# A change to a kernel

A Trainium2 kernel in Tile. Each change is traced through the code before it is run; then its result is given, and at the end why.

## The inputs

From the reference program:

~~~python
D_MODEL = 1024
BATCH = 1
SEQ = 1024
DEPTH = 1
HEAD_DIM = 64
FOX_HEADS = 8
FOX_WIDTH = FOX_HEADS * HEAD_DIM
DIFF_HEADS = 4
DIFF_QK_DIM = 64
DIFF_V_DIM = 2 * DIFF_QK_DIM
DIFF_WIDTH = DIFF_HEADS * DIFF_V_DIM
MIX_WIDTH = FOX_WIDTH + DIFF_WIDTH
D_FF = ((8 * D_MODEL + 767) // 768) * 256
BLOCK_Q = 128
EPS = 1e-6
NEG_INF = -1e30
SPLIT_SIZES = (
    FOX_WIDTH,
    FOX_WIDTH,
    FOX_WIDTH,
    FOX_HEADS,
    2 * DIFF_HEADS * DIFF_QK_DIM,
    2 * DIFF_HEADS * DIFF_QK_DIM,
    DIFF_WIDTH,
)
IN_WIDTH = sum(SPLIT_SIZES)
MIX_WIDTH_2 = D_MODEL
POOL_WIDTH = MIX_WIDTH_2 // 2
POOL_WINDOWS = (2, 4, 8, 16)
N_POOL_GROUPS = len(POOL_WINDOWS)
POOL_GROUP = POOL_WIDTH // N_POOL_GROUPS
NA_WIDTH = MIX_WIDTH_2 - POOL_WIDTH
NA_HEAD_DIM = 64
NA_HEADS = NA_WIDTH // NA_HEAD_DIM
GRID_W = 64
WIN_ROWS = 8
WIN_COLS = 16
COL_BLOCK = 16
COL_BAND = 2 * WIN_COLS
N_COL_BLOCKS = GRID_W // COL_BLOCK
D_FF_2 = 4 * D_MODEL
IN_WIDTH_2 = POOL_WIDTH + 3 * NA_WIDTH
def setup_inputs(seed=0):
    out = dict(first_inputs(seed))
    for name, value in second_inputs(seed + 1).items():
        if name != "x":
            out[name + "_2"] = value
    return out
def setup_inputs(seed=0):
    import zlib
    import numpy as np
    out = dict(_drawn_inputs(seed))
    spreads = {}
    factors = {'lambda_k1': 3.017,
     'lambda_q2': 3.182,
     'diff_norm_g': 4.685,
     'ffn_norm_g': 4.048,
     'norm_mix_g_2': 4.786,
     'norm_mlp_g_2': 3.349,
     'final_g_2': 2.875}
    for name, (base, spread) in spreads.items():
        noise = np.random.default_rng([zlib.crc32(name.encode()), seed]).standard_normal(out[name].shape)
        drawn = base * np.exp(spread * noise) if base else spread * noise
        out[name] = __import__('jax').numpy.asarray(drawn.astype(out[name].dtype))
    for name, factor in factors.items():
        out[name] = (out[name] * factor).astype(out[name].dtype)
    return out
~~~

## The kernel

This version passes the check below. Parts that the changes do not touch are left out, as marked.

~~~python
from contextlib import ExitStack
import numpy as np
import concourse.bass as bass
import concourse.tile as tile
from concourse import mybir
from concourse.masks import make_identity
from concourse._compat import with_exitstack
F32 = mybir.dt.float32
F32R = mybir.dt.float32r
AF = mybir.ActivationFunctionType
ALU = mybir.AluOpType
PSUM = bass.MemoryType.PSUM
DRAM = bass.MemoryType.DRAM
P = 128
NT = 8
NK = 8
S = 1024
EPS = 1e-6
NEG = -1e30
LAM_INIT = 0.2
BIG = 3.0e38
LAG = 2
# ... lines 23 to 27 left out
def f32(ap):
    return ap.bitcast(F32)
class Weights:
    def __init__(self, k, raw_pool, depth):
        self.k, self.raw_pool, self.depth = k, raw_pool, depth
        self.todo, self.loaded = [], []
        self.pool_low = False
    def add(self, aps):
        self.todo += aps
    def prefetch(self, depth=None):
        while self.todo and len(self.loaded) < (depth or self.depth):
            ap = self.todo.pop(0)
            n = ap.shape[-1]
            raw = self.raw_pool.tile([P, 2112], F32, tag="raw", name="raw")
            self.k.nc.sync.dma_start(raw[:, :n], ap)
            self.loaded.append((raw, n))
    def raw_piece(self):
        self.prefetch(1)
        raw, n = self.loaded.pop(0)
        self.prefetch()
        return raw[:, :n]
    def ring(self, *pools):
        self.slots = [p for p, n in pools for _ in range(n)]
    def get(self):
        self.prefetch(1)
        raw, n = self.loaded.pop(0)
        out, m = [], n // 2
        for k in range(2):
            pool = self.slots.pop(0)
            self.slots.append(pool)
            h = pool.tile([P, max(m, 1024)], F32R, tag="wh", name="wh")
            l = pool.tile([P, max(m, 1024)], F32R, tag="wl", name="wl")
            self.k.split(h[:, :m], l[:, :m], raw[:, k * m:(k + 1) * m], self.pool_low)
            out.append((h[:, :m], l[:, :m]))
        self.prefetch()
        return out
class Kern:
    def __init__(self, tc, ctx, a):
        self.tc, self.nc, self.a = tc, tc.nc, a
        nc = self.nc
        self.const = ctx.enter_context(tc.tile_pool(name="const", bufs=1))
        self.raw = ctx.enter_context(tc.tile_pool(name="rawp", bufs=2))
        self.sm = ctx.enter_context(tc.tile_pool(name="small", bufs=8))
        self.ps = ctx.enter_context(tc.tile_pool(name="ps", bufs=4, space=PSUM))
        self.dram = ctx.enter_context(tc.tile_pool(name="scr", bufs=1, space=DRAM))
        self.ident = self.const.tile([P, P], F32, name="ident")
        make_identity(nc, self.ident)
        self.mhalf = self.const.tile([P, 1], F32, name="mhalf")
        nc.vector.memset(self.mhalf, -0.5)
        self.w = Weights(self, self.raw, 2)
    def one(self):
        return self.ps.tile([P, 512], F32, tag="one", name="one", bufs=8)
    def stat(self, n=1):
        return self.sm.tile([P, n], F32, tag=f"st{n}", name="st")
    def split(self, h, l, src, pool=False):
        self.nc.scalar.activation(h, src, AF.Copy)
        (self.nc.gpsimd if pool else self.nc.vector).tensor_tensor(l, src, f32(h), ALU.subtract)
    def rstd(self, ss, width, pool=False):
        v = self.stat()
        (self.nc.gpsimd if pool else self.nc.vector).tensor_scalar(v, ss, 1.0 / width, EPS, ALU.mult, ALU.add)
        r = self.stat()
        self.nc.gpsimd.tensor_tensor(r, v, self.mhalf, ALU.pow)
        return r
    def rms(self, y, x, g, out=None, width=1024):
        ss = self.stat()
        self.nc.scalar.activation(y, x, AF.Square, accum_out=ss)
        r = self.rstd(ss, width)
        self.nc.vector.scalar_tensor_tensor(y if out is None else out, x, r, g, ALU.mult, ALU.mult)
    def gain(self, pool, i, name):
        g = pool.tile([P, 1024], F32, tag=name, name=name, bufs=1)
        self.nc.sync.dma_start(g, self.a["gains"][i:i + 1, :].partition_broadcast(P))
        return g
    def to_act(self, y, t):
        nc = self.nc
        actH, actL = self.act
        for b in range(2):
            ps = self.one()
            for j in range(4):
                k = 4 * b + j
                nc.tensor.transpose(ps[:, j * P:(j + 1) * P], y[:, k * P:(k + 1) * P], self.ident)
            v = ps.rearrange("p (k t) -> p k t", t=P)
            self.split(actH[:, 4 * b:4 * b + 4, t * P:(t + 1) * P],
                       actL[:, 4 * b:4 * b + 4, t * P:(t + 1) * P], v)
    def act_tiles(self, pool):
        aH = pool.tile([P, NK, S], F32R, name="actH")
        aL = pool.tile([P, NK, S], F32R, name="actL")
        self.act = (aH, aL)
        return aH, aL
    def proj_T(self, ps, w, cols, half, part=None):
        aH, aL = self.act
        n = 0
        for j in range(2):
            wH, wL = (y.rearrange("p (k c) -> p k c", k=4) for y in w[j])
            for w_, ac in ((wH, aH), (wH, aL), (wL, aH)):
                for k in range(4):
                    if part is None or n // 8 == part:
                        self.nc.tensor.matmul(ps, lhsT=w_[:, k, cols:cols + P],
                                              rhs=ac[:, 4 * j + k, half * 512:half * 512 + 512],
                                              start=(n == 0), stop=(n == 23))
                    n += 1
    def proj_tok(self, ps, w, t):
        aH, aL = self.act
        n = 0
        for j in range(2):
            wH, wL = (y.rearrange("p (k c) -> p k c", k=4) for y in w[j])
            for w_, ac in ((wH, aH), (wL, aH), (wH, aL)):
                for k in range(4):
                    self.nc.tensor.matmul(ps, lhsT=ac[:, 4 * j + k, t * P:(t + 1) * P], rhs=w_[:, k, :],
                                          start=(n == 0), stop=(n == 23))
                    n += 1
# ... lines 138 to 157 left out
        def one():
            nonlocal fd, nf
            g, c = fill.pop(0)
            g()
            fd += c
            nf += 1
# ... lines 164 to 199 left out
    def load_qk(self, pool, qd, kd, hd, bufs):
        nc = self.nc
        qh = pool.tile([P, S], F32R, tag="qh", name="qh", bufs=bufs)
        ql = pool.tile([P, S], F32R, tag="ql", name="ql", bufs=bufs)
        khl = pool.tile([P, S], F32R, tag="khl", name="khl", bufs=bufs)
        e = slice(hd * 64, (hd + 1) * 64)
        for j in range(2):
            h = slice(j * 64, (j + 1) * 64)
            nc.sync.dma_start(f32(khl)[h], kd[j, e])
            nc.sync.dma_start(f32(qh)[h], qd[0, e])
            nc.sync.dma_start(f32(ql)[h], qd[1, e])
        return qh, ql, khl
    def load_v(self, pool, vd, c0, n):
        nc = self.nc
        out = []
        kts = 1024 // n
        for j in range(NT // kts):
            v = pool.tile([P, 1024], F32R, tag="v", name="v", bufs=4)
            v = v.rearrange("p (t c) -> p t c", c=n)
            nc.sync.dma_start(f32(v), vd[:, j * kts:(j + 1) * kts, c0:c0 + n])
            out += [v[:, k, :] for k in range(kts)]
        return out
    def transposes(self, pool, pair, g):
        nc = self.nc
        out = []
        for m in range(g + 1):
# ... lines 226 to 233 left out
            ph = pool.tile([P, 512], F32R, tag="pth", name="pth", bufs=4)
            pl = pool.tile([P, 512], F32R, tag="ptl", name="ptl", bufs=4)
# ... lines 236 to 238 left out
    def head_out(self, pool, dst, ps, odd, n, view=None):
        nc = self.nc
        lo, hi = (64, 0) if odd else (0, 64)
        tmp = pool.tile([P, n], F32, tag="htmp", name="htmp", bufs=1)
        nc.scalar.activation(tmp[lo:lo + 64, :], ps[hi:hi + 64, :n], AF.Copy)
        a, b = ps[lo:lo + 64, :n], tmp[lo:lo + 64, :]
        if view:
            a, b = view(a), view(b)
        nc.vector.tensor_tensor(dst, a, b, ALU.add)
    def evac_qk(self, pool, ps, scale):
        nc = self.nc
        h = pool.tile([P, 512], F32R, tag="sh", name="sh")
        l = pool.tile([P, 512], F32R, tag="sl", name="sl")
        nc.scalar.activation(h, ps, AF.Copy, scale=scale)
        nc.vector.scalar_tensor_tensor(l, ps, scale, f32(h), ALU.mult, ALU.subtract)
        return h, l
    def norm_load(self, pool, gi):
        nc = self.nc
        xt, ys = [None] * NT, [None] * NT
        def load(t):
            xt[t] = pool.tile([P, S], F32, tag="e", name="xt", bufs=6)
            nc.sync.dma_start(xt[t], self.a["x"][t * P:(t + 1) * P, :])
        load(0)
        g = pool.tile([P, S], F32, tag="bias", name="gmix")
        nc.sync.dma_start(g, self.a["gains"][gi:gi + 1, :].partition_broadcast(P))
        load(1)
        load(2)
        self.w.prefetch(1)
        def norm(t):
            if t + 3 < NT:
                load(t + 3)
            ys[t] = pool.tile([P, S], F32, tag="b", name="y")
            self.rms(ys[t], xt[t], g)
        return norm, lambda t: self.to_act(ys[t], t)
    def block1_mix(self, enter_x):
        nc, tc, a = self.nc, self.tc, self.a
        mxd = [self.dram.tile([P, S], F32, name=f"mx{i}") for i in range(8)]
        vd = [self.dram.tile([P, NT, 512], F32, name=f"vd{i}") for i in range(4)]
        qd = [self.dram.tile([2, P, S], F32, name=f"q{i}") for i in range(8)]
        kd = [self.dram.tile([2, P, S], F32, name=f"k{i}") for i in range(8)]
        cd = self.dram.tile([8, S], F32, name="cd")
# ... lines 280 to 283 left out
        at_ctx = tc.tile_pool(name="att", bufs=2)
        at = at_ctx.__enter__()
        cT = at.tile([P, NT, 8], F32, name="cT", bufs=1)
        lam = at.tile([P, 1], F32, name="lam", bufs=1)
        tri = at.tile([P, P], F32, name="tri", bufs=1)
        gd = at.tile([P, P], F32, name="gd", bufs=1)
        at2_ctx = tc.tile_pool(name="att2", bufs=2)
        with tc.tile_pool(name="act", bufs=1, side="right") as apool, \
                tc.tile_pool(name="w1", bufs=2, side="right") as wp, \
                tc.tile_pool(name="stage", bufs=2, side="right") as st:
            self.act_tiles(apool)
            with tc.tile_pool(name="w1b", bufs=2, side="right") as wpb:
                self.w.ring((wp, 2), (wpb, 2))
                self.w.depth, self.w.pool_low = 1, True
                norm, trans = self.norm_load(at, 0)
                self.w.pool_low = False
                for t in range(NT):
                    norm(t)
                    if t == 1:
                        w = self.w.get()
                self.w.depth, self.w.pool_low = 2, True
                lf = at.tile([P, NT, 8], F32, name="lf", bufs=1)
                for t in range(NT + LAG):
                    if t < NT:
                        trans(t)
                    if t == 5:
                        w1 = self.w.get()
                        self.w.pool_low = False
                    if t >= LAG:
                        self.proj_v(st, w, vd, 0, t - LAG, lf)
                nc.sync.dma_start(tri, a["tri"])
                nc.sync.dma_start(gd, a["gd"][0:1, :].partition_broadcast(P))
                nc.vector.tensor_scalar(gd, gd, 1.0 - LAM_INIT, None, ALU.mult)
                self.lambda_(at, lam)
                for t in range(NT):
                    self.proj_v(st, w1, vd, 1, t, lf)
                    if t == 1:
                        finish = self.forget(at, lf, cT, cd)
                    if t == 3:
                        w = self.w.get()
# ... lines 324 to 330 left out
            at2 = at2_ctx.__enter__()
            self.w.ring((wp, 2))
            fill, done = [], {("f", 0): 0, ("f", 1): 0}
            for kind, i in self.FILL:
# ... lines 335 to 341 left out
            fox = lambda i: self.fox_pair(at, at2, i, qd[i], kd[i], vd, cd, cT, tri, mxd[i], done["f", i])
            diff = lambda h: self.diff_head(at, at2, h, qd[4 + h], kd[4 + h], vd, gd, lam, mxd[4 + h], done["d", h])
            units = fox(0) + fox(1) + diff(0) + fox(2) + diff(1) + fox(3) + diff(2) + diff(3)
            steps = self.pipeline(units)
# ... lines 346 to 354 left out
    FILL = (("v", 2), ("d", 0), ("f", 2), ("d", 1), ("f", 3), ("v", 3), ("d", 2), ("d", 3))
    def proj_v(self, st, w, vd, pc, t, lf=None):
# ... lines 357 to 360 left out
        vt = st.tile([P, 512], F32R, tag="sh", name="vt")
# ... lines 362 to 370 left out
        if pc == 0:
            nc.vector.tensor_copy(lf[:, t, :], ps[:, 256:264])
    def proj_v_all(self, st, vd, pc):
        w = []
        def f(t):
            if t == 0:
                w.append(self.w.get())
            self.proj_v(st, w[0], vd, pc, t)
        return [(lambda t=t: f(t), 2.6) for t in range(NT)]
    def proj_qk(self, st, qd, kd, i, w=None):
        nc = self.nc
        state = {"w": w}
        def f(qi, half, part):
            if state["w"] is None:
                state["w"] = self.w.get()
            if part == 0:
                state["ps"] = self.one()
            ps = state["ps"]
            self.proj_T(ps, state["w"], qi * P, half, part)
            if part == 2:
                hl = self.evac_qk(st, ps, 0.125 if qi == 0 else 1.0)
                for x in range(2):
                    nc.sync.dma_start((qd, kd)[qi][i][x, :, half * 512:(half + 1) * 512], f32(hl[x]))
        return [(lambda q=q, h=h, p=p: f(q, h, p), 1.73) for q in range(2) for h in range(2) for p in range(3)]
    def lambda_(self, vp, lam):
        nc, a = self.nc, self.a
        lv_ = vp.tile([P, 256], F32, tag="htmp", name="lv", bufs=1)
        lv = lv_.rearrange("p (a b) -> p a b", a=4)
        nc.sync.dma_start(lv_, a["lams"][0:1, :].partition_broadcast(P))
        prod = vp.tile([P, 64], F32, tag="dt1", name="lprod", bufs=1)
# ... lines 401 to 410 left out
    def forget(self, at, lfT, cT, cd):
        nc, a = self.nc, self.a
        mk = lambda nm: at.tile([8, S], F32, tag="e", name=nm, bufs=6)
        lf = mk("lf")
# ... lines 415 to 419 left out
        b = at.tile([8, 1], F32, tag="bf", name="bf", bufs=1)
# ... lines 421 to 438 left out
        def finish():
            ps = self.one()
            for t in range(NT):
                nc.tensor.transpose(ps[:, t * 8:t * 8 + 8], u[:, t * P:(t + 1) * P], self.ident[:8, :8])
            nc.vector.tensor_copy(cT.rearrange("p t h -> p (t h)"), ps[:, :64])
        return finish
    GROUPS = (2, 0, 3, 1)
    @staticmethod
    def pipeline(units, lags=(2, 3, 4)):
        out = []
        n = len(units)
        get = lambda k, j: units[k][j] if 0 <= k < n and len(units[k]) > j else []
        for k in range(-2, n + 5):
            out += get(k + 2, 4)
            s1, s2, s3, s4 = get(k, 0), *(get(k - d, j + 1) for j, d in enumerate(lags))
            h = (len(s1) + 1) // 2
            out += s1[:h] + s2 + s3[:1] + s1[h:] + s4 + s3[1:]
        return out
    def fox_pair(self, at, at2, i, qd, kd, vd, cd, cT, tri, mxd, need):
# ... lines 458 to 460 left out
        def load(hd):
            h = 2 * i + hd
            nc_row = at.tile([P, S], F32, tag="bias", name="negc")
            nc.sync.dma_start(nc_row, cd[h:h + 1, :].partition_broadcast(P))
            st[hd] = self.load_qk(at2, qd, kd, hd, 3) + (self.load_v(at2, vd[i // 2], (h % 4) * P, P), nc_row)
        def scores(u, hd, g, q):
            if u["first"] and hd == 0 and q == 0:
                st["mix"] = at2.tile([P, S], F32, tag="mix", name="mix", bufs=1)
# ... lines 469 to 473 left out
            b = at.tile([P, S], F32, tag="b", name="b")
# ... lines 475 to 477 left out
            e = at.tile([P, S], F32, tag="e", name="e", bufs=6)
# ... lines 479 to 499 left out
                def trans(u=u, g=g):
                    u["pts"] = self.transposes(at2, u["e"], g)
# ... lines 502 to 507 left out
    def diff_head(self, at, at2, h, qd, kd, vd, gd, lam, mxd, need):
# ... lines 509 to 511 left out
        def load():
            st["al"] = at.tile([P, S], F32, tag="bias", name="alibi")
            nc.sync.dma_start(st["al"], self.a["alibi"][:, h, :])
            st["qk"] = [self.load_qk(at2, qd, kd, c, 3) for c in range(2)]
            st["v"] = self.load_v(at2, vd[2 + h // 2], (h % 2) * 256, 256)
        def scores(u, g, q, c):
            if u["first"] and q == 0 and c == 0:
                st["mix"] = at2.tile([P, S], F32, tag="mix", name="mix", bufs=1)
# ... lines 520 to 524 left out
            if c == 0:
                e = at.tile([P, S], F32, tag="e", name="e", bufs=6)
            else:
                e = at.tile([P, S], F32, tag="b", name="e1")
# ... lines 529 to 532 left out
            else:
                e0 = u["e"][q][:, :nk]
                nc.gpsimd.tensor_scalar(e[:, :nk], e[:, :nk], r, lam, ALU.mult, ALU.mult)
                nc.gpsimd.tensor_scalar(e0, e0, u["r"], 1.0, ALU.mult, ALU.mult)
                nc.gpsimd.tensor_tensor(e0, e0, e[:, :nk], ALU.subtract)
        def values(u, g, q):
# ... lines 539 to 547 left out
            t1 = at.tile([P, P], F32, tag="dt1", name="dt1", bufs=1)
            t2 = at.tile([P, P], F32, tag="dt2", name="dt2", bufs=4)
# ... lines 550 to 556 left out
        def turn(u, g):
            tp = self.one()
            for q in range(2):
                nc.tensor.transpose(tp[:, q * P:(q + 1) * P], u["o"][q], self.ident)
            nc.scalar.activation(st["mix"][:, 2 * g * P:(2 * g + 2) * P], tp[:, :256], AF.Copy)
            if g == self.GROUPS[-1]:
                nc.sync.dma_start(mxd, st["mix"])
        for g in self.GROUPS:
            u = {"e": [], "o": [], "first": g == self.GROUPS[0]}
            def trans(u=u, g=g):
                u["pts"] = self.transposes(at2, u["e"], g)
# ... lines 568 to 572 left out
                          [(load, 0.0, need)] if u["first"] else []))
        return units
    def mix_raw(self, mxd, c):
        m = self.raw.tile([P, 2112], F32, tag="raw", name="mixin")
        m = m[:, :2048].rearrange("p (k t) -> p k t", k=2)
        for kk in range(2):
            self.nc.sync.dma_start(m[:, kk, :], mxd[2 * c + kk])
        return m
    def mix_load(self, mxd, c, m=None):
        if m is None:
            m = self.mix_raw(mxd, c)
        mh, ml = self.ahal()
        for kk in range(2):
            self.split(mh[:, kk, :], ml[:, kk, :], m[:, kk, :])
        return mh, ml
    def mix_ops(self, mxd, c):
        return self.mix_load(mxd, c) + (self.w.get(),)
    def w_out(self, x, mxd, cs):
        ops = {}
        def f(c, t):
            if t == 0:
                ops[c] = self.mix_ops(mxd, c)
            self.down(x, [ops[c]], t)
        return [(lambda c=c, t=t: f(c, t), 2.6) for c in cs for t in range(NT)]
    def w_out_early(self, x, mxd, cs, ops, mix0):
        def f(c, t):
            if c == cs[0] and t == 0:
                ops[c] = self.mix_load(mxd, c, m=mix0) + (self.w.get(),)
            elif t == 0:
                ops[c] += (self.w.get(),)
            if c == cs[0]:
                self.nc.sync.dma_start(x[t], self.a["x"][t * P:(t + 1) * P, :])
            if t == 4 and c + 1 not in ops and c != cs[-1]:
                ops[c + 1] = self.mix_load(mxd, c + 1)
            self.down(x, [ops[c]], t)
        return [(lambda c=c, t=t: f(c, t), 2.6) for c in cs for t in range(NT)]
    def ahal(self):
        return (self.ap.tile([P, 2, S], F32R, tag="ah", name="ah"),
                self.ap.tile([P, 2, S], F32R, tag="al", name="al"))
    AHEAD = 4
    def opened(self, es, name, bufs, side="left"):
        return es.enter_context(self.tc.tile_pool(name=name, bufs=bufs, side=side, reuse_waits="tile"))
    def sub(self, out, a, b, pool=True):
        (self.nc.gpsimd if pool else self.nc.vector).tensor_tensor(out, a, b, ALU.subtract)
    def add(self, out, a, b, pool=True):
        (self.nc.gpsimd if pool else self.nc.vector).tensor_tensor(out, a, b, ALU.add)
    def prod(self, ps, pairs, first, last=True):
        n, total = 0, 3 * len(pairs)
        for which in range(3):
            for ah, al, bh, bl in pairs:
                l, r = ((ah, bh), (ah, bl), (al, bh))[which]
                self.nc.tensor.matmul(ps, lhsT=l, rhs=r, start=(first and n == 0), stop=(n == total - 1),
                                      skip_group_check=True)
                n += 1
    def norm_tile(self, pool, x, t, gs, bufs):
        y = pool.tile([P, S], F32, tag="y", name="y", bufs=bufs)
        for g in gs[:-1]:
            self.rms(y, x[t], g, out=x[t])
        self.rms(y, x[t], gs[-1])
        return y
    def last_tile(self, pool, x, right, left, g, final):
        nc = self.nc
        y = pool.tile([P, S], F32, tag="y", name="y", bufs=4)
        v = None
        for c, f in ((512, right), (0, left)):
            f()
            xs = x[:, c:c + 512]
# ... lines 640 to 647 left out
        r = self.stat()
        nc.gpsimd.tensor_tensor(r, v, self.mhalf, ALU.pow)
        nc.scalar.activation(y[:, 512:], x[:, 512:], AF.Copy, scale=r)
        nc.vector.scalar_tensor_tensor(y[:, :512], x[:, :512], r, g[:, :512], ALU.mult, ALU.mult)
        for c, eng in ((0, nc.sync), (512, nc.scalar)):
            eng.dma_start(final[:, c:c + 512], y[:, c:c + 512])
    def turn_split(self, src, name, j):
        ps = self.one()
        for k in range(4):
            self.nc.tensor.transpose(ps[:, k * P:(k + 1) * P], src[:, k * P:(k + 1) * P], self.ident)
        h, l = self.acts[name]
        self.split(h[:, :, j * P:(j + 1) * P], l[:, :, j * P:(j + 1) * P], ps.rearrange("p (k t) -> p k t", t=P))
    def load_raw(self, src):
        t = self.raw.tile([P, 2112], F32, tag="raw", name="raw")[:, :src.shape[-1]]
        self.nc.sync.dma_start(t, src)
        return t
    def w_split(self, u, name, src, pool=False):
        h = self.wr.tile([P, 512], F32R, tag="wh", name="wh", bufs=8)
        l = self.wr.tile([P, 512], F32R, tag="wl", name="wl", bufs=8)
        self.split(h, l, src, pool)
        u[name] = (h, l)
    def w_sums(self, u, raw, pool):
        q = [raw[:, k * 512:(k + 1) * 512] for k in range(4)]
        s3 = pool.tile([P, 512], F32, tag="tq", name="s3", bufs=2)
        self.sub(s3, q[0], q[2])
        self.add(q[2], q[2], q[3])
        self.sub(q[0], q[2], q[0])
        self.sub(q[1], q[1], q[0])
        u["src"] = {"s2": q[0], "s1": q[2], "s3": s3, "a22": q[3], "s4": q[1]}
    def w_rest(self, u, *names):
        for n in names:
            self.w_split(u, n, u["src"][n])
    def wide(self, ps, u, w, act, first):
        (wh, wl), (bh, bl) = u[w], self.acts[act]
        self.prod(ps, [(wh[:, k * P:(k + 1) * P], wl[:, k * P:(k + 1) * P], bh[:, k, :], bl[:, k, :])
                       for k in range(4)], first)
    def wide_users(self, misc, md, n, gated, late):
        nc = self.nc
        where = [(c, p) for c, np_ in enumerate(self.chunks(n)) for p in range(np_)]
        def users(k):
            f = {}
            c, p = where[k]
            def new(q):
                f[q] = misc.tile([P, 512], F32, tag="y", name="f", bufs=6)
                return f[q]
            def store(q):
                late.append(lambda t=f[q]: nc.sync.dma_start(md[c][:, (0, 2, 1, 3)[q], p, :], t))
            def combine(dst, ps, other, neg):
                if neg:
                    nc.vector.tensor_tensor(dst, other, ps, ALU.subtract)
                else:
                    nc.vector.tensor_tensor(dst, ps, other, ALU.add)
            def gate(q, ps, other, neg=False):
                d = new(q)
                if other is not None:
                    combine(d, ps, other, neg)
                    ps = d
                nc.scalar.activation(d, ps, AF.Silu)
            def up(q, ps, other, neg=False):
                if other is None:
                    nc.vector.tensor_tensor(f[q], ps, f[q], ALU.mult)
                else:
                    t = misc.tile([P, 512], F32, tag="tq", name="cu", bufs=2)
                    combine(t, ps, other, neg)
                    nc.vector.tensor_tensor(f[q], t, f[q], ALU.mult)
                store(q)
            def relu(q, ps, other, neg=False):
                d = new(q)
                if other is not None:
                    combine(d, ps, other, neg)
                    ps = d
                nc.scalar.activation(d, ps, AF.Relu)
                nc.scalar.activation(d, d, AF.Square)
                store(q)
# ... lines 722 to 724 left out
    def chunks(n):
        return [min(4, n - k) for k in range(0, n, 4)]
    def ffn(self, x, xd, mxd, wo, close_w, gi, n, gated, wts, wd, md, finish):
        nc, tc = self.nc, self.tc
        E = mybir.EngineType
        L = self.AHEAD
        mixin = self.mix_raw(mxd, 3)
        wraw = self.load_raw(wo)
        close_w()
# ... lines 734 to 736 left out
        slot = lambda: op.tile([P, 4, 512], F32R, tag="o", name="o")
        two = lambda tag: (aB.tile([P, 4, 512], F32R, tag=tag + "h", name=tag + "h"),
                           aB.tile([P, 4, 512], F32R, tag=tag + "l", name=tag + "l"))
# ... lines 740 to 753 left out
        def stores(keep):
            while len(late) > keep:
                late.pop(0)()
        users = self.wide_users(misc, md, n, gated, late)
        G = len(users)
# ... lines 759 to 761 left out
        man.enter_context(tc.manual_schedule(engines={E.Activation, E.DVE, E.Pool, E.SP}))
        def p1(i):
            u = us[i]
            b = u["b"] = self.one()
            self.wide(b, u, "a11", "b11", True)
            u["p1"] = p1p.tile([P, 512], F32, tag="p1", name="p1")
            nc.scalar.activation(u["p1"], b, AF.Copy)
        def p2(i):
            u = us[i]
            self.wide(u["b"], u, "a12", "b21", False)
            u["use"](0, u["b"], None)
        raws = [first(0), first(1)]
        r = [None] * NT
        def scaled(t):
            nc.vector.scalar_tensor_tensor(x[t], x[t], r[t], g, ALU.mult, ALU.mult)
# ... lines 777 to 801 left out
        def sums(j):
            lo, hi = x[j], x[j + 4]
            t2 = misc.tile([P, 512], F32, tag="y", name="t2s", bufs=6)
            self.sub(lo[:, :512], hi[:, :512], lo[:, :512], False)
            self.sub(t2, hi[:, 512:], lo[:, :512], False)
            self.sub(hi[:, :512], hi[:, 512:], hi[:, :512])
            self.sub(lo[:, 512:], t2, lo[:, 512:])
            ts[j] = (("b22", hi[:, 512:]), ("t1", lo[:, :512]), ("t2", t2), ("t3", hi[:, :512]), ("t4", lo[:, 512:]))
        def turn(j):
            for nm, src in ts[j]:
                self.turn_split(src, nm, j)
# ... lines 813 to 832 left out
        raws.append(self.load_raw(wts[1]))
        wc = 4 * 512
        hid = lambda c, q: md[c][:, q].rearrange("p a b -> p (a b)")
        wsrc = lambda c, q, w: wd[c][:, q * w:(q + 1) * w]
        o2, o1, B = [], [], [None] * 4
        def operand(o, raw, part):
            if part == 0:
                o += [flat(slot()), flat(slot())]
            sl = slice(part * 1024, part * 1024 + 1024)
            self.split(o[-2][:, sl], o[-1][:, sl], raw[:, sl])
        for i in range(G):
            u = us[i]
# ... lines 845 to 850 left out
            mk = lambda nm: misc.tile([P, 512], F32, tag=nm, name=nm)
# ... lines 852 to 865 left out
            if not nxt:
                operand(o1, raws.pop(0), 1)
                B[0], B[1] = raws.pop(0), self.load_raw(wsrc(0, 1, wc))
            if nxt:
                stores(0)
# ... lines 871 to 893 left out
            if ahead:
                p2(i + L)
            if i == G - 4:
                t = self.raw.tile([P, 2112], F32, tag="raw", name="raw")[:, :wc]
                raws += [t, self.load_raw(wts[i + 2])]
                nc.sync.dma_start(t, wsrc(0, 2, wc))
            elif i + 2 < G:
                raws.append(self.load_raw(wts[i + 2]))
            if i == G - 3:
                raws.append(self.load_raw(hid(0, 0)))
            elif i == G - 2:
                raws.append(self.load_raw(wsrc(0, 0, wc)))
            if nxt:
                stores(1 if ahead else 0)
# ... lines 908 to 915 left out
        mt = lambda: mq.tile([P, 2048], F32, tag="mq", name="mq")
        A = [None] * 4
# ... lines 918 to 929 left out
        r_u = ExitStack()
        u23 = self.opened(r_u, "u23", 1, "right")
        U = u23.tile([P, 4, 512], F32, tag="u3", name="u3")
        for what, q in ((B, 3), (A, 1), (B, 2)):
            what[q] = self.load_to(wq, "wq", wsrc(0, q, wc) if what is B else hid(0, q))
        r2 = ExitStack()
        r2.callback(r_op.close)
# ... lines 937 to 940 left out
    def load_to(self, pool, tag, src):
        t = pool.tile([P, 2048], F32, tag=tag, name=tag)[:, :src.shape[-1]]
        self.nc.sync.dma_start(t, src)
        return t
    def ffn_deep(self, x, U, hid, wsrc, n, slot, mq, wq, ready, finish):
# ... lines 946 to 948 left out
        X = lambda q, j: x[(q // 2) * 4 + j][:, (q % 2) * 512:(q % 2) * 512 + 512]
# ... lines 950 to 956 left out
        def load(c, what, q):
            if c > end:
                return
            ch = chunks[c]
            w = ch["w"]
            if what == "A":
                ch["A"][q] = self.load_to(*((wq, "wq") if q == 1 else (mq, "mq")), hid(c, q))
            elif q < 2:
                ch["B"][q] = self.load_raw(wsrc(c, q, w))
            else:
                ch["B"][q] = self.load_to(wq, "wq", wsrc(c, q, w))
        def temps(c):
            ch = chunks[c]
            ch["sa"] = mq.tile([P, 2048], F32, tag="mq", name="sa")[:, :ch["w"]]
            ch["tb"] = wq.tile([P, 2048], F32, tag="wq", name="tb")[:, :ch["w"]]
        def halves(w):
            h = (w // 512 + 1) // 2 * 512
            return ((0, h), (h, w))
        def sums(c, k):
            ch = chunks[c]
            if k in ch["o"]:
                return
            A, B, w = ch["A"], ch["B"], ch["w"]
            if k == 5:
                temps(c)
            sa, tb = ch.get("sa"), ch.get("tb")
            fa, fb = {5: ((self.add, sa, A[2], A[3]), (self.sub, tb, B[1], B[0])),
                      6: ((self.sub, sa, sa, A[0]), (self.sub, tb, B[3], tb)),
                      3: ((self.sub, sa, A[1], sa), None),
                      7: ((self.sub, A[2], A[0], A[2]), (self.sub, B[1], B[3], B[1])),
                      4: (None, (self.sub, tb, tb, B[2]))}.get(k, (None, None))
            for f, pool in ((fa, True), (fb, False)):
                if f:
                    for lo, hi in halves(w):
                        f[0](f[1][:, lo:hi], f[2][:, lo:hi], f[3][:, lo:hi], pool)
            if k == 5:
                load(c + 1, "B", 0)
        def splits(c, k):
# ... lines 995 to 1001 left out
            o = {}
            def half(nm, src):
                h, l = o[nm] = [slot().rearrange("p a b -> p (a b)") for _ in range(2)]
                for lo, hi in halves(w):
                    self.split(h[:, lo:hi], l[:, lo:hi], src[:, lo:hi])
# ... lines 1007 to 1020 left out
        def mm(ps, o, j, start, np_):
            ah, al, bh, bl = o
            n, total = 0, 3 * np_
            for p in range(np_):
                sl, sb = slice(p * 512 + j * P, p * 512 + (j + 1) * P), slice(p * 512, p * 512 + 512)
                for l, r in ((ah, bh), (ah, bl), (al, bh)):
                    nc.tensor.matmul(ps, lhsT=l[:, sl], rhs=r[:, sb], start=(start and n == 0), stop=(n == total - 1),
                                     skip_group_check=True)
                    n += 1
        def acc(dst, ps, op=ALU.add):
            nc.vector.tensor_tensor(dst, dst, ps, op)
# ... lines 1032 to 1075 left out
    def na_v(self, pool, w, pc, t):
        nc = self.nc
        ps = self.one()
        self.proj_tok(ps[:, :256], w, t)
        vt = pool.tile([P, 512], F32R, tag="sh", name="vt", bufs=2)
        v4 = vt.rearrange("p (u s e) -> p u s e", u=2, s=4)
        s4 = ps[:, :256].rearrange("p (u s e) -> p u s e", u=2, s=2)
        self.split(v4[:, :, 0:4:3, :], v4[:, :, 1:3, :], s4)
        for r in range(2):
            nc.sync.dma_start(self.vnd[t // 2, :, (t % 2) * 2 + r, pc * 512:(pc + 1) * 512],
                              f32(vt)[r * 64:(r + 1) * 64])
    def block2_mix(self, x, mxd, w_out_start):
        nc, tc, a = self.nc, self.tc, self.a
        vnd = self.vnd
        qd = [self.dram.tile([2, P, S], F32, name=f"nq{i}") for i in range(4)]
        kd = [self.dram.tile([2, P, S], F32, name=f"nk{i}") for i in range(4)]
        with tc.tile_pool(name="na", bufs=2, side="right", reuse_waits="tile") as at, \
                tc.tile_pool(name="st2", bufs=2, side="right", reuse_waits="tile") as st:
# ... lines 1094 to 1112 left out
    def na_proj(self, at, st, qd, kd, i):
        nc = self.nc
        state = {"w": None}
        def f(qi, half, part):
# ... lines 1117 to 1124 left out
            h = st.tile([P, 512], F32R, tag="sh", name="sh")
            l = st.tile([P, 512], F32R, tag="sl", name="sl")
            f = at.tile([P, 512], F32, tag="ws", name="sf", bufs=1)
# ... lines 1128 to 1136 left out
            for x, sx in ((0, h), (1, l)):
                d, src = (qd, kd)[qi][i][x], f32(sx)
                if qi == 0:
                    d = d.rearrange("e (j f c) -> e j f c", j=4, f=2)[:, :, half, :]
                    src = src.rearrange("e (j c) -> e j c", j=4)
                else:
                    d = d[:, half * 512:(half + 1) * 512]
                nc.sync.dma_start(d, src)
        return [(lambda q=q, h=h, p=p: f(q, h, p), 1.73) for q in range(2) for h in range(2) for p in range(3)]
    def na_pair(self, at, i, qd, kd, vnd, mxd):
# ... lines 1147 to 1149 left out
        def load(hd):
            if hd == 0:
                st["mix"] = at.tile([P, S], F32, tag="mix", name="mix", bufs=2)
            st[hd] = self.load_qk(at, qd, kd, hd, 2)
        def scores(u, hd, j):
# ... lines 1155 to 1160 left out
            bias = at.tile([P, 2, 384], F32, tag="nbias", name="nbias")
            nc.sync.dma_start(bias.rearrange("p a b -> p (a b)"), self.a["nab"][h, j])
            u["v"] = at.tile([P, 4, P], F32R, tag="nv", name="nv", bufs=3)
            nc.sync.dma_start(f32(u["v"]), vnd[:, b0:b0 + 32, :, h * P:(h + 1) * P].rearrange("g c r e -> (c r) g e"))
            e = u["e"] = at.tile([P, 2, 384], F32, tag="ne", name="ne", bufs=3)
# ... lines 1166 to 1173 left out
        def trans(u):
            u["pts"] = []
            for blocks in (((0, 1), (1, 0), (0, 2), (1, 1)), ((0, 0), (1, 2))):
                tp = self.one()
                n = len(blocks) * P
                for m, (hf, kb) in enumerate(blocks):
                    nc.tensor.transpose(tp[:, m * P:(m + 1) * P], u["e"][:, hf, kb * P:(kb + 1) * P], self.ident)
                ph = at.tile([P, n], F32R, tag=f"nph{n}", name="nph", bufs=n // 256)
                pl = at.tile([P, n], F32R, tag=f"npl{n}", name="npl", bufs=n // 256)
                self.split(ph, pl, tp[:, :n])
                u["pts"].append((ph, pl))
        def values(u, hd, j):
            o = self.one()
            plan = [(1, 0, 0, 256, 0), (2, 0, 256, 256, 0), (0, 1, 0, 128, 0), (3, 1, 128, 128, 128)]
            for m, (g, s, off, n, col) in enumerate(plan):
                for x in range(2):
                    nc.tensor.matmul(o[:, col:col + n], lhsT=u["v"][:, g, :], rhs=u["pts"][s][x][:, off:off + n],
                                     start=(m == 0 and x == 0), stop=(m == 3 and x == 1))
            mix = st["mix"]
            dst = mix[hd * 64:(hd + 1) * 64].rearrange("p (r jj c) -> p r jj c", jj=4, c=16)[:, :, j, :]
            self.head_out(at, dst, o, hd == 1, 256, view=lambda t: t.rearrange("p (r c) -> p r c", c=16))
            if hd == 1 and j == 3:
                nc.sync.dma_start(mxd, mix)
# ... lines 1197 to 1203 left out
    def pool_mix(self, at, st, mxd):
        nc, a = self.nc, self.a
        wf = at.tile([P, 512], F32, tag="ws", name="wpf", bufs=1)
        nc.sync.dma_start(wf, a["wpool"])
        wh = at.tile([P, 512], F32R, name="wph", bufs=1)
        wl = at.tile([P, 512], F32R, name="wpl", bufs=1)
        self.split(wh, wl, wf)
        psc = at.tile([P, 4], F32, name="psc", bufs=1)
        nc.sync.dma_start(psc, a["pscale"])
        rc = at.tile([P, 64], F32, name="rc", bufs=1)
        nc.sync.dma_start(rc, a["rcount"].partition_broadcast(P))
        state = {}
        def proj(g, half, part):
            if g % 2 == 0 and half == 0 and part == 0:
                state["w"] = self.w.get()
            if half == 0 and part == 2:
                u = state["u"] = at.tile([P, 1040], F32, tag="u", name="u", bufs=1)
# ... lines 1221 to 1230 left out
        def sums(g, n):
            u, gs, size = state[g]["u"], state[g], 2 << g
            if n == 0:
                gs["s"], gs["m"] = at.tile([P, 1040], F32, tag="ws", name="ws", bufs=1), 1039
                nc.vector.tensor_tensor(gs["s"][:, :1039], u[:, 0:1039], u[:, 1:1040], ALU.add)
                return
            s = gs["s"]
            if n <= g:
                step = 1 << n
                m = gs["m"] = gs["m"] - step
                nc.vector.tensor_tensor(s[:, :m], s[:, 0:m], s[:, step:m + step], ALU.add)
                return
            off = 8 - size // 2
            edge = at.tile([P, 16], F32, tag="edge", name="edge")
            for k, t0 in ((0, 0), (1, S - 8)):
                ek, r_ = edge[:, k * 8:k * 8 + 8], rc[:, g * 16 + k * 8:g * 16 + k * 8 + 8]
                nc.vector.tensor_tensor(ek, s[:, off + t0:off + t0 + 8], r_, ALU.mult)
                nc.vector.tensor_tensor(ek, ek, u[:, 8 + t0:16 + t0], ALU.subtract)
            um = u[:, 8:8 + S]
            nc.vector.scalar_tensor_tensor(um, s[:, off:off + S], 1.0 / size, um, ALU.mult, ALU.subtract)
            nc.vector.tensor_copy(um[:, :8], edge[:, :8])
            nc.vector.tensor_copy(um[:, S - 8:], edge[:, 8:])
            gs["hl"] = []
            for half in range(2):
                mh = st.tile([P, 512], F32R, tag="sh", name="pmh")
                ml = st.tile([P, 512], F32R, tag="sl", name="pml")
                self.split(mh, ml, um[:, half * 512:half * 512 + 512])
                gs["hl"].append((mh, ml))
        def mixg(g):
            mix = at.tile([P, S], F32, tag="mix", name="mix", bufs=2)
            for half in range(2):
                sl = slice(half * 512, half * 512 + 512)
                mh, ml = state[g]["hl"][half]
                ps = self.one()
                for n, (w_, m2) in enumerate(((wh, mh), (wh, ml), (wl, mh))):
                    nc.tensor.matmul(ps, lhsT=w_[:, g * P:(g + 1) * P], rhs=m2, start=(n == 0), stop=(n == 2))
                nc.scalar.activation(mix[:, sl], ps, AF.Copy, scale=psc[:, g:g + 1])
            nc.sync.dma_start(mxd[g], mix)
        out = []
# ... lines 1270 to 1277 left out
    def run(self, out):
        nc, tc, a = self.nc, self.tc, self.a
        ex = ExitStack()
        ex.enter_context(tc.manual_schedule(engines={mybir.EngineType.PE}))
        opened = self.opened
        rx, rw = ExitStack(), ExitStack()
        def enter_x():
            xp = opened(rx, "xres", 1, "right")
            wH = opened(rw, "wH", 3, "right")
            self.ap = opened(rw, "ahal", 2, "right")
            self.w.ring((wH, 3))
            self.w.pool_low = True
            self.ops = {}
            return [xp.tile([P, S], F32, name=f"x{t}") for t in range(NT)]
        x, mxd = self.block1_mix(enter_x)
        xd = [self.dram.tile([P, S], F32, name=f"xd{t}") for t in range(NT)]
        hidden = lambda nm, n: [self.dram.tile([P, 4, np_, 512], F32, name=f"{nm}{c}")
                                for c, np_ in enumerate(self.chunks(n))]
        self.vnd = self.dram.tile([4, 64, 4, 1024], F32, name="vn")
# ... lines 1297 to 1299 left out
        def finish1(stage, x, steps, l2, r2, u23):
# ... lines 1301 to 1308 left out
            npool = opened(nf, "nf", 1)
            gs = [self.gain(npool, i, n) for i, n in ((2, "gfin"), (3, "gmix2"))]
            ys, rs = [None] * NT, [None] * NT
            wh, wl = (u23.tile([P, 4, 512], F32R, tag=nm, name="w" + nm).rearrange("p a b -> p (a b)")
                      for nm in ("u2", "u3"))
            w0 = [(wh[:, k * 1024:(k + 1) * 1024], wl[:, k * 1024:(k + 1) * 1024]) for k in range(2)]
            def square(t):
                ss = self.stat()
                nc.scalar.activation(ys[t], x[t], AF.Square, accum_out=ss)
                rs[t] = self.rstd(ss, S, True)
            def norms(n):
                if n < NT:
                    ys[n] = npool.tile([P, S], F32, tag="y", name="y", bufs=4)
                    square(n)
                if 0 <= n - 1 < NT:
                    t = n - 1
                    nc.vector.scalar_tensor_tensor(x[t], x[t], rs[t], gs[0], ALU.mult, ALU.mult)
                    square(t)
                if 0 <= n - 2 < NT:
                    t = n - 2
                    nc.vector.scalar_tensor_tensor(ys[t], x[t], rs[t], gs[1], ALU.mult, ALU.mult)
# ... lines 1330 to 1375 left out
        mxd2 = [self.dram.tile([P, S], F32, name=f"my{i}") for i in range(8)]
        left = ExitStack()
        def w_out_start():
            st["actp"].close()
            self.ap = opened(left, "ahal2", 2)
            wX2 = opened(left, "wX2", 1)
            self.w.slots.append(wX2)
            self.w.add([a["wo2"][i] for i in range(3)])
            return self.mix_load(mxd2, 0) + (self.w.get(),)
# ... lines 1385 to 1387 left out
        def close_w():
            left.close()
            r3.close()
        def finish2(stage, x, steps, l2, r2, u23):
# ... lines 1392 to 1395 left out
            with tc.tile_pool(name="nf2", bufs=1, reuse_waits="tile") as npool:
                g = self.gain(npool, 5, "gfinal")
                ys, rs = [None] * NT, [None] * NT
                def norms(n):
                    if n < NT - 1:
                        ys[n] = npool.tile([P, S], F32, tag="y", name="y", bufs=4)
                        ss = self.stat()
                        nc.scalar.activation(ys[n], x[n], AF.Square, accum_out=ss)
                        rs[n] = self.rstd(ss, S, True)
                    if n:
                        t = n - 1
                        nc.vector.scalar_tensor_tensor(ys[t], x[t], rs[t], g, ALU.mult, ALU.mult)
                        nc.sync.dma_start(out[t * P:(t + 1) * P, :], ys[t])
# ... lines 1409 to 1429 left out
@with_exitstack
def body(ctx: ExitStack, tc: tile.TileContext, out, a):
    Kern(tc, ctx, a).run(out)
def _pieces(w, cols):
    w = w[:, cols]
    return w.reshape(8, P, w.shape[1]).transpose(1, 0, 2).reshape(P, -1)
def _down(w):
    n = w.shape[0] // 256
    return w.reshape(n, 2, P, w.shape[1]).transpose(0, 2, 1, 3).reshape(n, P, -1)
def _quads(w):
    return w.reshape(2, 4, P, 2, P).transpose(2, 3, 0, 1, 4).reshape(P, -1)
def _deep(w):
    w = w.reshape(-1, 2, P, 2, 512)
    return [w[c:c + 4].transpose(2, 1, 3, 0, 4).reshape(P, -1) for c in range(0, w.shape[0], 4)]
def _nab(rpb):
    rows, cols = np.arange(16), np.arange(64)
# ... lines 1446 to 1462 left out
def _layouts(i):
    A = {k: np.asarray(v) for k, v in i.items()}
# ... lines 1465 to 1504 left out
def kernel(**inputs):
# ... lines 1506 to 1510 left out
    for name, a in _layouts(inputs).items():
        arrays[f"in_{name}_dram"] = a
        args[name] = nc.dram_tensor(f"in_{name}_dram", a.shape, mybir.dt.from_np(a.dtype), kind="ExternalInput").ap()
    out = nc.dram_tensor("out_0_dram", (S, 1024), F32, kind="ExternalOutput").ap()
# ... lines 1515 to 1519 left out
~~~

## The check

Each version is built for the chip and then run in the instruction-level simulator with its race detector on. The run must end, and the outputs must be finite and agree with the reference within bounds. A version can fail by a data race, a semaphore race, a deadlock, NaN or inf, wrong values, a read of memory that it has not written, or a refusal by the build. The simulator fills memory that was never written with NaN and refuses most reads of bytes that still belong to an earlier tile. Tile gives a tile its slot at its first write; tiles of one tag take their slots in the order in which the code first writes them, while other ready work may be reordered; a deadlock over slots is found when the kernel is built.

## Change 1, to the kernel above

~~~diff
--- before.py
+++ after.py
@@ -38,7 +38,7 @@
         while self.todo and len(self.loaded) < (depth or self.depth):
             ap = self.todo.pop(0)
             n = ap.shape[-1]
-            raw = self.raw_pool.tile([P, 2112], F32, tag="raw", name="raw")
+            raw = (self.wider if n > 2048 else self.raw_pool).tile([P, max(n, 2048)], F32, tag="raw", name="raw")
             self.k.nc.sync.dma_start(raw[:, :n], ap)
             self.loaded.append((raw, n))
     def raw_piece(self):
@@ -55,8 +55,8 @@
         for k in range(2):
             pool = self.slots.pop(0)
             self.slots.append(pool)
-            h = pool.tile([P, max(m, 1024)], F32R, tag="wh", name="wh")
-            l = pool.tile([P, max(m, 1024)], F32R, tag="wl", name="wl")
+            h = pool.tile([P, max(-(-m // 64) * 64, 1024)], F32R, tag="wh", name="wh")
+            l = pool.tile([P, max(-(-m // 64) * 64, 1024)], F32R, tag="wl", name="wl")
             self.k.split(h[:, :m], l[:, :m], raw[:, k * m:(k + 1) * m], self.pool_low)
             out.append((h[:, :m], l[:, :m]))
         self.prefetch()
@@ -66,13 +66,17 @@
         self.tc, self.nc, self.a = tc, tc.nc, a
         nc = self.nc
         self.const = ctx.enter_context(tc.tile_pool(name="const", bufs=1))
+        self.const.tile([P, 32], F32, name="padl")
+        padr = ctx.enter_context(tc.tile_pool(name="padr", bufs=1, side="right"))
+        padr.tile([P, 56], F32, name="padr")
         self.raw = ctx.enter_context(tc.tile_pool(name="rawp", bufs=2))
         self.sm = ctx.enter_context(tc.tile_pool(name="small", bufs=8))
         self.ps = ctx.enter_context(tc.tile_pool(name="ps", bufs=4, space=PSUM))
         self.dram = ctx.enter_context(tc.tile_pool(name="scr", bufs=1, space=DRAM))
         self.ident = self.const.tile([P, P], F32, name="ident")
         make_identity(nc, self.ident)
-        self.mhalf = self.const.tile([P, 1], F32, name="mhalf")
+        self.cols = self.const.tile([P, 64], F32, name="cols")
+        self.mhalf, self.lam = self.cols[:, 0:1], self.cols[:, 1:2]
         nc.vector.memset(self.mhalf, -0.5)
         self.w = Weights(self, self.raw, 2)
     def one(self):
@@ -284,7 +288,7 @@
         at_ctx = tc.tile_pool(name="att", bufs=2)
         at = at_ctx.__enter__()
         cT = at.tile([P, NT, 8], F32, name="cT", bufs=1)
-        lam = at.tile([P, 1], F32, name="lam", bufs=1)
+        lam = self.lam
         tri = at.tile([P, P], F32, name="tri", bufs=1)
         gd = at.tile([P, P], F32, name="gd", bufs=1)
         at2_ctx = tc.tile_pool(name="att2", bufs=2)
@@ -292,8 +296,10 @@
                 tc.tile_pool(name="w1", bufs=2, side="right") as wp, \
                 tc.tile_pool(name="stage", bufs=2, side="right") as st:
             self.act_tiles(apool)
-            with tc.tile_pool(name="w1b", bufs=2, side="right") as wpb:
-                self.w.ring((wp, 2), (wpb, 2))
+            with tc.tile_pool(name="w1b", bufs=2, side="right") as wpb, \
+                    tc.tile_pool(name="w1c", bufs=1, side="right") as wpc:
+                self.w.wider = wpc
+                self.w.slots = [wpc, wpc, wpb, wpb, wp, wp, wpc, wpc]
                 self.w.depth, self.w.pool_low = 1, True
                 norm, trans = self.norm_load(at, 0)
                 self.w.pool_low = False
@@ -302,7 +308,7 @@
                     if t == 1:
                         w = self.w.get()
                 self.w.depth, self.w.pool_low = 2, True
-                lf = at.tile([P, NT, 8], F32, name="lf", bufs=1)
+                lf = at.tile([P, P], F32, tag="dt2", name="lf", bufs=4)[:, :64].rearrange("p (t h) -> p t h", h=8)
                 for t in range(NT + LAG):
                     if t < NT:
                         trans(t)
@@ -573,8 +579,8 @@
                           [(load, 0.0, need)] if u["first"] else []))
         return units
     def mix_raw(self, mxd, c):
-        m = self.raw.tile([P, 2112], F32, tag="raw", name="mixin")
-        m = m[:, :2048].rearrange("p (k t) -> p k t", k=2)
+        m = self.raw.tile([P, 2048], F32, tag="raw", name="mixin")
+        m = m.rearrange("p (k t) -> p k t", k=2)
         for kk in range(2):
             self.nc.sync.dma_start(m[:, kk, :], mxd[2 * c + kk])
         return m
@@ -658,7 +664,7 @@
         h, l = self.acts[name]
         self.split(h[:, :, j * P:(j + 1) * P], l[:, :, j * P:(j + 1) * P], ps.rearrange("p (k t) -> p k t", t=P))
     def load_raw(self, src):
-        t = self.raw.tile([P, 2112], F32, tag="raw", name="raw")[:, :src.shape[-1]]
+        t = self.raw.tile([P, 2048], F32, tag="raw", name="raw")[:, :src.shape[-1]]
         self.nc.sync.dma_start(t, src)
         return t
     def w_split(self, u, name, src, pool=False):
@@ -894,7 +900,7 @@
             if ahead:
                 p2(i + L)
             if i == G - 4:
-                t = self.raw.tile([P, 2112], F32, tag="raw", name="raw")[:, :wc]
+                t = self.raw.tile([P, 2048], F32, tag="raw", name="raw")[:, :wc]
                 raws += [t, self.load_raw(wts[i + 2])]
                 nc.sync.dma_start(t, wsrc(0, 2, wc))
             elif i + 2 < G:
@@ -1208,7 +1214,7 @@
         wh = at.tile([P, 512], F32R, name="wph", bufs=1)
         wl = at.tile([P, 512], F32R, name="wpl", bufs=1)
         self.split(wh, wl, wf)
-        psc = at.tile([P, 4], F32, name="psc", bufs=1)
+        psc = at.tile([P, 64], F32, name="psc", bufs=1)[:, :4]
         nc.sync.dma_start(psc, a["pscale"])
         rc = at.tile([P, 64], F32, name="rc", bufs=1)
         nc.sync.dma_start(rc, a["rcount"].partition_broadcast(P))
@@ -1231,7 +1237,7 @@
         def sums(g, n):
             u, gs, size = state[g]["u"], state[g], 2 << g
             if n == 0:
-                gs["s"], gs["m"] = at.tile([P, 1040], F32, tag="ws", name="ws", bufs=1), 1039
+                gs["s"], gs["m"] = at.tile([P, 1088], F32, tag="ws", name="ws", bufs=1), 1039
                 nc.vector.tensor_tensor(gs["s"][:, :1039], u[:, 0:1039], u[:, 1:1040], ALU.add)
                 return
             s = gs["s"]
@@ -1241,7 +1247,7 @@
                 nc.vector.tensor_tensor(s[:, :m], s[:, 0:m], s[:, step:m + step], ALU.add)
                 return
             off = 8 - size // 2
-            edge = at.tile([P, 16], F32, tag="edge", name="edge")
+            edge = at.tile([P, 24], F32, tag="edge", name="edge")[:, :16]
             for k, t0 in ((0, 0), (1, S - 8)):
                 ek, r_ = edge[:, k * 8:k * 8 + 8], rc[:, g * 16 + k * 8:g * 16 + k * 8 + 8]
                 nc.vector.tensor_tensor(ek, s[:, off + t0:off + t0 + 8], r_, ALU.mult)
~~~

### Trace

1. The hunks in order.
- `prefetch`: a piece with n > 2048 takes its raw tile from `self.wider`, the others from `raw_pool` at 2048 columns.
- `get`: tags `wh` and `wl` are rounded up to a multiple of 64 columns.
- `__init__`: unwritten pads `padl` and `padr`; `cols` [P, 64] replaces `mhalf`, with views `mhalf` (column 0) and `lam` (column 1).
- `block1_mix`: `lam` becomes the view. A new pool `w1c` (bufs=1, right side) is opened, `self.w.wider = wpc` is set, and the ring becomes an explicit eight-entry list. `lf` moves to tag `dt2`.
- `mix_raw`, `load_raw`, and the `i == G - 4` tile: 2112 columns become 2048.
- `pool_mix`: `psc` is a 4-column view of 64, `ws` grows to 1088, `edge` is a 16-column view of 24.

2. The narrower raw tiles. `mix_raw` used `m[:, :2048]` and now uses the whole 2048-column tile; `wc = 4 * 512` is 2048; `load_raw` slices to `src.shape[-1]`. Could a source exceed 2048? `_deep` gives at most 4 groups of 512 columns, which is 2048. The `wts` and `wo` widths come from `_layouts`, which is partly left out, but `w_sums` uses four quarters of 512, again 2048. No printed line needs more, so this closes.

3. `cols`. `nc.vector.memset(self.mhalf, -0.5)` writes column 0 and gives the tile its slot. Column 1 is written by `self.lambda_(at, lam)`, whose body is partly left out, and read in `diff_head` as the scalar operand of `nc.gpsimd.tensor_scalar(e[:, :nk], e[:, :nk], r, lam, ...)`. That is the same [P, 1] fp32 shape as before, and `diff_head` units are built after the call. Columns 0 and 1 are disjoint bytes, and `pow` reads column 0 only. Nothing reads columns 2 to 63. The pads are neither written nor read.

4. `lf`. The tile [P, 128] is cut to 64 columns and viewed as [P, 8, 8], and `tensor_copy(lf[:, t, :], ps[:, 256:264])` fills index t for t = 0 to 7. The same tag `dt2` with bufs=4 serves `diff_head`, whose `t2` is first written later. The reader of `lf` is `forget`, called in the `t == 1` trip of the second `proj_v` loop, after all eight writes. One of four slots is taken for that time, so there is no slot pressure.

5. `pool_mix`. `ws` is used as `gs["s"][:, :1039]`, inside 1088. `edge` covers 0 to 15 through k = 0 and 1 and is read at `:8` and `8:`, which after the slice is 8 to 15: all written. `psc` is filled by its DMA in four columns and read at g = 0 to 3. These close.

6. Space in the first phase grows by `w1c`: raw 2112 columns is 8448 B, plus `wh` and `wl` at 1088 columns, 4352 B each, 17152 B in all. The large printed neighbours are `act` (65536 B), `w1` and `w1b` (16384 B each), `stage` (8192 B), raw (16384 B), and `att` with `e` 24576, `b` 8192 and `bias` 8192. These leave more than 30 KiB below the roughly 208 KiB that the Trainium skill gives as usable per partition in its SBUF notes. `att2` is entered after `w1b` and `w1c` have closed.

7. Is `self.wider` set before any wide prefetch? `self.w.wider = wpc` precedes `self.norm_load(at, 0)`, whose `self.w.prefetch(1)` is the first prefetch printed. Lines 280 to 283 are left out; no judgement on them.

8. The ring, run by hand. Previously `ring((wp, 2), (wpb, 2))` gave [wp, wp, wpb, wpb], both pools with bufs=2. The first `get` took two `wh` tiles from `wp`, in two slots. Now `slots = [wpc, wpc, wpb, wpb, wp, wp, wpc, wpc]`. First `get`: at k = 0 the pop gives `wpc`, and at k = 1 the pop gives `wpc` again. Second `get` (t == 5): `wpb`, `wpb`, two slots. Third `get` (t == 3 of the next loop): `wp`, `wp`, two slots. The later ring reset returns to `wp`.

9. How many slots does `wpc` have for tag `wh`? `tc.tile_pool(name="w1c", bufs=1, side="right")`, and `pool.tile([P, ...], F32R, tag="wh", name="wh")` passes no bufs of its own. So there is one slot for `wh` and one for `wl`. The first `get` asks for two `wh` tiles, h0 and h1. Is h0 finished with before h1 must be written? `get` writes h0 by `self.split(h[:, :m], ...)` and then h1 by the same line. Tile gives the slot at first write, so the ScalarE copy into h1 must wait until every reader of h0 is done.

10. The readers of h0. The returned `w` goes to `self.proj_v(st, w, vd, 0, t - LAG, lf)` for token tiles 0 to 7. The body of `proj_v` is partly left out, but the printed projection over such a pair, `proj_tok`, runs `for j in range(2)` with `w[j]` inside one accumulation group: n from 0 to 23, `start=(n == 0), stop=(n == 23)`. Each half holds four of the eight contraction blocks (`k=4`), so every token tile's result needs both halves. Token tile 0 reads h0 in matmuls 0 to 3 and 8 to 11 and h1 in 12 to 15 and 20 to 23; token tile 7 reads h0 again.

11. Can reordering rescue it? PE is placed under `tc.manual_schedule(engines={mybir.EngineType.PE})`, so its order is that of the code: tile 0's h1 matmuls come before tile 1's h0 matmuls. The copy into h1 waits for h0's last reader at tile 7, which stands behind tile 0's read of h1, which waits for that copy. The cycle is closed and independent of timing. The same holds for `wl`.

12. Does the raw tile in `wpc` alter this? It has its own tag `raw`, so it neither lends nor takes a `wh` slot. The two trailing `wpc` entries are not reached before the ring is reset by the calls printed.

13. Weighing. The views, the `dt2` move and the trimmed raw tiles close. The single-slot `w1c` pool asked for two simultaneously live `wh` tiles does not: a slot cycle that holds on every schedule and would be met while the kernel is built. The remaining doubt is the hidden part of `proj_v`. The forecast is a deadlock over slots.

Verdict before the run: it deadlocks (chance of passing: 4 in 100).

### Result

The version deadlocked.

~~~text
DeadlockException: Deadlock detected!
Tile wh_169 (needed by I-171, InstActivation from kernel.py::87) is waiting for a slot of tag 'wh' (without tag= or offset=, a tile's tag is its name) of pool 'w1c' (bufs=1); all of that tag's slots are held by wh_165.
Tile y_205 (needed by I-207, InstActivation from kernel.py::97) is waiting for a slot of tag 'b' of pool 'att' (bufs=2); all of that tag's slots are held by y_187, y_197.
Tile raw_1020 (needed by I-1021, InstDMACopy from kernel.py::42) is waiting for a slot of tag 'raw' (without tag= or offset=, a tile's tag is its name) of pool 'rawp' (bufs=2); all of that tag's slots are held by raw_414, raw_770.
Tile wh_1174 (needed by I-1176, InstActivation from kernel.py::87) is waiting for a slot of tag 'wh' (without tag= or offset=, a tile's tag is its name) of pool 'w1' (bufs=2); all of that tag's slots are held by wh_762, wh_766.
If the tiles on a line above must be live at the same time, raise bufs= for their tag or give some of them another tag.
  line 1521, in kernel: with _tile.TileContext(nc) as tc:
~~~

## Trying a fix

Steps 8 to 11 found this fault: `wh_169` waits for the only `wh` slot of `w1c`, held by `wh_165`, while one accumulation reads both halves. `w1c` must supply two slots for `wh` and two for `wl`. The wide raw tile needs only one, so it takes its own pool.

~~~diff
--- before.py
+++ after.py
@@ -298,6 +298,7 @@
             self.act_tiles(apool)
             with tc.tile_pool(name="w1b", bufs=2, side="right") as wpb, \
-                    tc.tile_pool(name="w1c", bufs=1, side="right") as wpc:
-                self.w.wider = wpc
+                    tc.tile_pool(name="w1c", bufs=2, side="right") as wpc, \
+                    tc.tile_pool(name="w1r", bufs=1, side="right") as wpr:
+                self.w.wider = wpr
                 self.w.slots = [wpc, wpc, wpb, wpb, wp, wp, wpc, wpc]
                 self.w.depth, self.w.pool_low = 1, True
~~~

Both halves of the first piece now have slots, and a later `get` that reaches the trailing `wpc` entries does too. The new total for `w1c` and the raw pool is 17408 + 8448 = 25856 B, 8704 B more than before. The large printed pools then sum to 189696 B, and the small printed tiles add a few KiB, below about 208 KiB. Tiles in left-out lines and a second hidden wait remain the risk, judged modest. Chance of passing: 86 in 100.

The patched version passed the check.

The patched version passed the check and was not run on a chip. The patch cures the fault for the check and keeps all of the change, at 8704 B per partition. That one accumulation reads both halves is a guess at the left-out body of `proj_v`, which the run leaves unprinted. Opening `w1c` with `bufs=2` and leaving the raw tile there is another place to mend; `w1r` was not tested alone.

## Why change 1 failed

The rule comes from the code and the message: one tag of a pool holds as many live tiles as its `bufs`. `get` takes a `wh` and a `wl` tile for each of two halves and returns both halves together, and its calls pass no `bufs` of their own. In the passing kernel the first pair went to `wp`, opened with `bufs=2`, so each half had its slot.

On a chip. The build stops while the instructions are being ordered, so no program exists and nothing reaches a chip.

The trace in hindsight. Step 2 misdescribes `_deep`: an array it returns can be 2 * 2 * 4 * 512, or 8192, columns wide, and it is `wsrc` that cuts 2048 of them for `load_raw`, so the step's conclusion stands. Steps 8 to 11 decided it. The message settles the doubt about the unprinted body of `proj_v` only as far as the first tile staying held. The `wl` half of step 11 is not named by the message, though it follows from the same loop. Recounted, step 6's named pools come to 180992 B with `w1c`, 32000 B under 208 KiB, as it says. Step 12 says only of "the calls printed" that the trailing `wpc` entries are not reached before the ring is reset; the left-out lines 324 to 330 of `block1_mix` may hold another `get`. Step 7 likewise leaves lines there unjudged. The waits outside `w1c` were likely consequences, since the patched version passes with those pools untouched.

To carry over. When a change sends tiles to another pool, count the tiles of each tag that must be live together, here the two halves of one weight piece, and compare that with the `bufs` of the tag: the pool's, unless the `tile` call passes its own.
